# A change to a kernel

A Trainium2 kernel in raw Bass. Each change is traced through the code before it is run; then its result is given, and at the end why.

## The inputs

From the reference program:

~~~python
D_MODEL = 1024
BATCH = 1
SEQ = 1024
DEPTH = 1
CTX_LEN = 256
GRID_W = 64
CHUNK = 64
EPS = 1e-6
GLA_HEADS = 4
GLA_DK = 64
GLA_DV = 128
GLA_INNER = GLA_HEADS * GLA_DV
GLA_RANK = 16
GLA_GATE_NORM = 16.0
SSD_HEADS = 8
SSD_P = 64
SSD_N = 64
SSD_GROUPS = 2
SSD_INNER = SSD_HEADS * SSD_P
SSD_CONV_DIM = SSD_INNER + 2 * SSD_GROUPS * SSD_N
CONV_K = 3
D_MIX = GLA_INNER + SSD_INNER
D_FF = -(-8 * D_MODEL // (3 * 256)) * 256
PROJ_SIZES = (GLA_HEADS * GLA_DK, GLA_HEADS * GLA_DK, GLA_INNER, GLA_INNER, 2 * GLA_RANK,
              SSD_INNER, SSD_CONV_DIM, 2 * SSD_HEADS)
D_IN_PROJ = sum(PROJ_SIZES)
PROJ_SPLITS = tuple(int(s) for s in np.cumsum(PROJ_SIZES)[:-1])
DEPTH_2 = 2
N_META = 16
POOL_WIDTH = D_MODEL // 2
POOL_WINDOWS = (2, 4, 8, 16)
POOL_GROUPS = len(POOL_WINDOWS)
POOL_GROUP_DIM = POOL_WIDTH // POOL_GROUPS
N_HEADS = 8
QK_NOPE_DIM = 64
QK_ROPE_DIM = 32
QK_HEAD_DIM = QK_NOPE_DIM + QK_ROPE_DIM
V_HEAD_DIM = 64
MLA_WIDTH = N_HEADS * V_HEAD_DIM
def setup_inputs(seed=0):
    out = dict(first_inputs(seed))
    for name, value in second_inputs(seed + 1).items():
        if name != "x":
            out[name + "_2"] = value
    return out
def setup_inputs(seed=0):
    import zlib
    import numpy as np
    out = dict(_drawn_inputs(seed))
    spreads = {}
    factors = {'ctx': 2.94,
     'c_ctx': 4.583,
     'conv_b': 5.998,
     'gla_bg_f': 3.611,
     'gla_bg_b': 3.731,
     'meta_tokens_2': 6.7,
     'norm_gain_2': 8.0,
     'pool_scale_2': 8.0,
     'q_a_norm_gain_2': 8.0,
     'kv_a_norm_gain_2': 8.0,
     'w_q_b_2': 3.538,
     'q_norm_gain_2': 8.0,
     'k_norm_gain_2': 8.0}
    for name, (base, spread) in spreads.items():
        noise = np.random.default_rng([zlib.crc32(name.encode()), seed]).standard_normal(out[name].shape)
        drawn = base * np.exp(spread * noise) if base else spread * noise
        out[name] = __import__('jax').numpy.asarray(drawn.astype(out[name].dtype))
    for name, factor in factors.items():
        out[name] = (out[name] * factor).astype(out[name].dtype)
    return out
~~~

## The kernel

This version passes the check below. Parts that the changes do not touch are left out, as marked.

~~~python
import concourse.bass as bass
from concourse import mybir
from contextlib import ExitStack
ALU = mybir.AluOpType
ACT = mybir.ActivationFunctionType
AX = mybir.AxisListType
F32 = mybir.dt.float32
F32R = mybir.dt.float32r
BF16 = mybir.dt.bfloat16
I32 = mybir.dt.int32
NCTX, NLAT, NT = 256, 1024, 1280
NM = 16
L2 = NLAT + NM
NTB = 9
# ... lines 15 to 27 left out
UNITS = {
# ... lines 29 to 45 left out
    for k, nk, c, n in UNITS[name]:
# ... lines 47 to 59 left out
ROWS = {}
# ... lines 61 to 71 left out
    def up(self, *step, by=1):
        self.n += by
        if step:
            self.mark(*step)
        return self.sem, by
    def mark(self, *step):
        assert step not in self.said, step
        self.said.add(step)
        self.at[step] = self.n
# ... lines 81 to 90 left out
        self.engine, self.ins = engine, ins
    def then_inc(self, sem, by):
        if self.ins is not None:
            self.ins.then_inc(sem, by)
        self.engine.last = (sem, self.engine.raised.get(sem.num, 0) + by)
        self.engine.raised[sem.num] = self.engine.last[1]
class Engine:
    def __init__(self, e=None):
        self.e, self.seen, self.raised, self.last = e, {}, {}, None
    def wait_ge(self, sem, v):
        if v > self.seen.get(sem.num, 0):
            self.seen[sem.num] = v
            if self.e is not None:
                self.e.wait_ge(sem, v)
# ... lines 105 to 108 left out
    def matmul(self, out, w, x, start, stop):
        return Issued(self, self.e and self.e.matmul(out, w, x, start=start, stop=stop, skip_group_check=True))
    def transpose(self, out, a, ident):
        return Issued(self, self.e and self.e.transpose(out, a, ident))
    def activation(self, out, a, func, scale=1.0, bias=None):
        e = self.own()
        if bias is None:
            return Issued(self, e and e.activation(out, a, func, scale=scale))
        return Issued(self, e and e.activation(out, a, func, bias=bias, scale=scale))
# ... lines 118 to 157 left out
        self.ins = ins
    def then_inc(self, sem, by):
        if self.ins is not None:
            self.ins.then_inc(sem, by)
class Banks:
    def __init__(self):
        self.of = {}
# ... lines 165 to 167 left out
    def take(self, key, count, *step, n=1, align=1, among=range(8)):
        ring = tuple(among)
        k = self.k.get(ring, 0) % len(ring)
        while k + n > len(ring) or k % align:
            k = (k + 1) % len(ring)
        self.k[ring] = k + n
        b = ring[k]
        self.of[key] = b
        free = [self.leave[b + i] for i in range(n) if self.leave[b + i] is not None]
        for i in range(n):
            self.leave[b + i] = (count, step)
        return b, [c[s] for c, s in free]
class Weights:
    NS, NH = 3, 4
    def __init__(self, S, H, L, land, hi, lo, aps):
        self.S, self.H, self.L, self.land, self.hi, self.lo, self.aps = S, H, L, land, hi, lo, aps
        self.seq, self.half, self.by, self.last, self.count = [], [], {}, {}, 0
# ... lines 185 to 188 left out
    def take(self, key, name, i, raw, count, *step):
        u = self.u
        self.u += 1
        if u == len(self.seq):
            self.seq.append((name, i, raw))
            self.half.append(self.count)
            self.count += not raw
        assert self.seq[u] == (name, i, raw)
        self.last[key] = u
        self.by[u] = (count, step)
        return u
# ... lines 200 to 202 left out
    def staged(self, u):
        k, nk, c, n = self.shape(u)
        return self.S[:, u % self.NS, 0:nk * n]
    def halves(self, u):
        k, nk, c, n = self.shape(u)
        return [x[:, self.half[u] % self.NH, 0:nk * n] for x in (self.H, self.L)]
    def used(self, u):
        count, step = self.by[u]
# ... lines 211 to 216 left out
def sp_weights(e, W, upto):
    while W.sp_u <= min(upto, len(W.seq) - 1):
# ... lines 219 to 221 left out
        k, nk, c, n = UNITS[name][i]
# ... lines 223 to 231 left out
def act_weights(e, W, upto):
    while W.hi_u <= min(upto, len(W.seq) - 1):
        u = W.hi_u
        W.hi_u += 1
        if W.seq[u][2]:
            continue
        e.wait_ge(*W.land[u % W.NS][u])
        v = W.half_before(u)
        if v is not None:
            e.wait_ge(*W.used(v))
        e.copy(W.halves(u)[0], W.staged(u)).then_inc(*W.hi.up(u))
def dve_weights(e, W, upto):
    while W.lo_u <= min(upto, len(W.seq) - 1):
        u = W.lo_u
        W.lo_u += 1
        if W.seq[u][2]:
            if W.seq[u][0] == "wm" and W.seq[u][1] >= 16:
                W.rows(e, W.seq[u][1])
            continue
        hi, lo = W.halves(u)
        v = W.half_before(u)
        if v is not None:
            e.wait_ge(*W.used(v))
# ... lines 255 to 261 stand in the diff
        k1, nk, c, w = UNITS[name][i]
        u = W.take(key, name, i, False, done, "unit", W.u)
# ... lines 264 to 287 stand in the diff
            if 0 <= i - k < n:
                yield k, i - k, i
# ... lines 290 to 297 left out
def mixer(K):
    nc, I, W, bank, psum, C, R, P = K.nc, K.I, K.W, K.bank, K.psum, K.C, K.R, K.P
# ... lines 300 to 306 left out
    with ExitStack() as fk:
        fk.enter_context(nc.sbuf_tensor("below_halves", [128, 23312], F32))
        hh = fk.enter_context(nc.sbuf_tensor("hh", [128, 8, 512], F32R))
        hl = fk.enter_context(nc.sbuf_tensor("hl", [128, 8, 512], F32R))
    with ExitStack() as fk:
        fk.enter_context(nc.sbuf_tensor("below_junk", [128, 14608], F32))
# ... lines 313 to 315 left out
    def cut(x, off, shape):
        n = 1
        for d_ in shape:
            n *= d_
        x = x[:, off:off + n]
        if len(shape) == 2:
            return x.rearrange("p (a b) -> p a b", b=shape[1])
        if len(shape) == 3:
            return x.rearrange("p (a b c) -> p a b c", b=shape[1], c=shape[2])
        if len(shape) == 4:
            return x.rearrange("p (a b c d) -> p a b c d", b=shape[1], c=shape[2], d=shape[3])
        return x
# ... lines 328 to 356 left out
    with ExitStack() as fk:
        fk.enter_context(nc.sbuf_tensor("below_outputs", [128, 16640], F32))
        K.yhl = [[fk.enter_context(nc.sbuf_tensor(f"y{ch}_{n}", [128, 8, 512], F32R)) for n in ("hi", "lo")]
# ... lines 360 to 377 left out
        c0 = ROWS["c"][0]
# ... lines 379 to 383 left out
        c0 = ROWS["c"][0]
# ... lines 385 to 399 left out
        A = smod.act
# ... lines 401 to 416 left out
        D = smod.dve
# ... lines 418 to 437 left out
        todo = [("norm", ch + 1, s) for s in NORM] if ch < 2 else [("conv", *c) for c in CONV]
        heads = 6 if ch else 5
        n = [0]
        def tick():
            n[0] += 1
            k = 1 if ch < 2 else 0 if n[0] <= heads else 2
            out, todo[:k] = todo[:k], []
            return out
# ... lines 446 to 464 left out
    W.rows = late_row
    def pe_root(e, ch):
        N = chunks[ch][2]
        b, free = bank.take(("root", ch), sproj.act, "root", ch)
# ... lines 469 to 473 left out
        T, A, D = sssd.pe, sssd.act, sssd.dve
# ... lines 475 to 495 left out
        T, A, D = sssd.pe, sssd.act, sssd.dve
# ... lines 497 to 513 left out
        T, A, D = sssd.pe, sssd.act, sssd.dve
# ... lines 515 to 534 left out
        T, D, A = sproj.pe, sproj.dve, sproj.act
        pe_root(e, 0)
        for ch, (src, s0, N, base) in enumerate(chunks):
# ... lines 538 to 542 left out
            def rhs(ci, k):
                return hh[:, k, 0:N], hl[:, k, 0:N], D["lo", ch, k]
# ... lines 545 to 583 left out
        T, D, A, G = sproj.pe, sproj.dve, sproj.act, sproj.pool
# ... lines 585 to 621 left out
        for ch, (src, s0, N, base) in enumerate(chunks):
# ... lines 623 to 669 left out
        T, D, A = sproj.pe, sproj.dve, sproj.act
# ... lines 671 to 723 left out
        for ch, (src, s0, N, base) in enumerate(chunks):
# ... lines 725 to 747 left out
        T, D, A, G = sproj.pe, sproj.dve, sproj.act, sproj.pool
# ... lines 749 to 756 left out
        for ch, (src, s0, N, base) in enumerate(chunks):
# ... lines 758 to 788 left out
        T, D = sgla.pe, sgla.dve
# ... lines 790 to 796 left out
        T, A, D = sgla.pe, sgla.act, sgla.dve
# ... lines 798 to 807 left out
        T, A, D, G = sssd.pe, sssd.act, sssd.dve, sssd.pool
# ... lines 809 to 903 left out
        T, A, D = sgla.pe, sgla.act, sgla.dve
# ... lines 905 to 910 left out
        e.activation(w, w, ACT.Exp, scale=-1.0).then_inc(*A.up())
# ... lines 912 to 918 left out
        T, A, D, G = sssd.pe, sssd.act, sssd.dve, sssd.pool
# ... lines 920 to 963 left out
        T, A, D = sgla.pe, sgla.act, sgla.dve
# ... lines 965 to 972 left out
        T, A, D, G = sssd.pe, sssd.act, sssd.dve, sssd.pool
# ... lines 974 to 993 left out
                e.tensor_copy(dst, ps).then_inc(*D.up("st", n))
# ... lines 995 to 999 left out
                e.tensor_tensor(dst, dst, ps, ALU.add).then_inc(*D.up("st", n))
# ... lines 1001 to 1080 left out
        T, A, D, G = sssd.pe, sssd.act, sssd.dve, sssd.pool
# ... lines 1082 to 1110 left out
        D = sssd.dve
# ... lines 1112 to 1122 left out
        T, A, D = sgla.pe, sgla.act, sgla.dve
# ... lines 1124 to 1149 left out
        T, A, D = sgla.pe, sgla.act, sgla.dve
# ... lines 1151 to 1169 left out
        T, A, D = sgla.pe, sgla.act, sgla.dve
# ... lines 1171 to 1203 left out
        lo, s = q4 * 512, n % 2
# ... lines 1205 to 1219 left out
        T, A, D, G = sgla.pe, sgla.act, sgla.dve, sgla.pool
        b, free = bank.take(("yo", j), D, "yo", j, n=2, align=2, among=(4, 5) if j < 4 else (4, 5, 6, 7))
# ... lines 1222 to 1237 left out
        T, A, D = sgla.pe, sgla.act, sgla.dve
# ... lines 1239 to 1247 left out
        T, A, D = sgla.pe, sgla.act, sgla.dve
# ... lines 1249 to 1258 left out
        T, A, D = sgla.pe, sgla.act, sgla.dve
        b, free = bank.take(("turn", j), D, "out", j, among=(6, 7) if j < 4 else (2, 3))
# ... lines 1261 to 1271 left out
        (hi, lo), y = out_halves(j)
        e.wait_ge(*sgla.pe["turn", j])
        e.activation(hi, y, ACT.Copy, scale=P["glan"]).then_inc(*sgla.act.up("out", j))
    def dve_out(e, j):
        (hi, lo), y = out_halves(j)
# ... lines 1277 to 1292 left out
        T, A, D, G = sgla.pe, sgla.act, sgla.dve, sgla.pool
# ... lines 1294 to 1325 left out
        T, A, D, G = sgla.pe, sgla.act, sgla.dve, sgla.pool
# ... lines 1327 to 1340 left out
        T, A, D, G = sgla.pe, sgla.act, sgla.dve, sgla.pool
# ... lines 1342 to 1360 left out
        T, A, D, G = sgla.pe, sgla.act, sgla.dve, sgla.pool
# ... lines 1362 to 1403 left out
        T, A, D, G = sgla.pe, sgla.act, sgla.dve, sgla.pool
# ... lines 1405 to 1421 left out
        D = sgla.dve
# ... lines 1423 to 1425 left out
        for c, last in ((ogd[0], 2), (ogd[1], 3)):
# ... lines 1427 to 1430 left out
        for c, last in ((ogd[0], 6), (ogd[1], 7)):
# ... lines 1432 to 1468 left out
class Norm:
    def __init__(self, key, st, x, N, A, dst, sq4, rs, ready, nch=1, have=False, kt=8, dim=1024, free=(),
                 late=(), by_two=None):
        self.by_two = by_two
        self.key, self.st, self.x, self.N, self.A, self.dst, self.sq4, self.rs = key, st, x, N, A, dst, sq4, rs
        self.ready, self.nch, self.have, self.kt, self.dim, self.free, self.late = ready, nch, have, kt, dim, free, late
    def squares(self):
        return [("sq", self, j) for j in range(self.kt // 2)]
    def scales(self):
        return [("sc", self, k) for k in range(self.kt)]
    def steps(self, *gaps):
        a, b, c = gaps or (0, 0, 0)
        out = [("load", self.key, 0)]
        if not self.have:
            out += a * GAP + self.squares() + b * GAP + [("root", self, 0)] + c * GAP + [("rec", self, 0)]
        return out + self.scales()
def pe_norm(e, n, bank, psum, ones):
    T, A, D = n.st.pe, n.st.act, n.st.dve
    w = n.N // n.nch
    for c in range(n.nch):
        b, free = bank.take(("root", n.key, c), A, "root", n.key, c)
# ... lines 1490 to 1494 left out
def act_norm(e, what, n, k, bank, psum, eps):
    T, A, D = n.st.pe, n.st.act, n.st.dve
# ... lines 1497 to 1503 left out
    if what == "root":
        w = n.N // n.nch
        for c in range(n.nch):
            e.wait_ge(*T["root", n.key, c])
            e.activation(n.rs[:, c * w:(c + 1) * w], psum[:, bank.of["root", n.key, c], 0:w], ACT.Sqrt,
                         scale=1.0 / n.dim, bias=eps).then_inc(*A.up("root", n.key, c))
def dve_norm(e, what, n, k):
    T, A, D = n.st.pe, n.st.act, n.st.dve
# ... lines 1512 to 1517 left out
    elif what == "rec":
        for c in range(n.nch):
            e.wait_ge(*A["root", n.key, c])
        e.reciprocal(n.rs, n.rs).then_inc(*D.up("rec", n.key))
    elif what == "sc":
        for c, s in (*n.ready, *n.late):
            e.wait_ge(*c[s])
        if not n.have:
            e.wait_ge(*D["rec", n.key])
        e.scalar_tensor_tensor(n.dst[:, k], n.x[:, k], n.A[:, k:k + 1], n.rs, ALU.mult, ALU.mult).then_inc(
            *D.up("sc", n.key, k))
# ... lines 1529 to 1543 stand in the diff
    else:
# ... lines 1545 to 1551 stand in the diff
    if h.B is None:
        e.tensor_tensor(h.lo[:, k], h.src[:, k], hi, ALU.subtract).then_inc(*D.up("lo", h.key, k))
    else:
        e.scalar_tensor_tensor(h.lo[:, k], h.src[:, k], h.B[:, k:k + 1], hi, ALU.add, ALU.subtract).then_inc(
            *D.up("lo", h.key, k))
class Beside:
    def __init__(self, run):
        self.todo, self.run = [], run
    def tick(self, n=1):
        for _ in range(n):
            if self.todo:
                self.run(self.todo.pop(0))
    def flush(self):
        self.tick(len(self.todo))
def blocks(K):
    nc, I, W, bank, psum, C, R, P = K.nc, K.I, K.W, K.bank, K.psum, K.C, K.R, K.P
# ... lines 1568 to 1571 left out
    U, HT, HC = 4160, 520, 260
# ... lines 1573 to 1582 left out
    sout, sffn, slay = K.sout, K.sffn, K.slay
# ... lines 1584 to 1594 left out
    def y_half(ch, k):
        hi, lo = K.yhl[ch]
        ready = K.sgla.dve["out", 4 * ch + 3] if k < 4 else K.h_ssd[ch](k - 4)
        return hi[:, k], lo[:, k], ready
    def residual(key, st, ch, col, dst, sq4, ready, free, by_two=None):
# ... lines 1600 to 1616 left out
    n_pre = [Norm(("pre", ch), sout, xc, 512, aff[:, 3, :], nx[ch], sqf if ch else v(0, 4, 512), rs2[:, 0:512],
                  last_of(sout, ("post", ch)),
                  free=[(sout.pe, ("root", ("post", 1), 0))] if ch else [(K.sgla.dve, ("lo", ("y", 1), 3))],
# ... lines 1620 to 1626 stand in the diff
                      [(sout.pe, ("root", ("pre", 1), 0))])
    n_in = [Norm(("in", 0, 0), sffn, w0, HT, P["ng2_0"], w0, v(8, 4, HT, off=1024), rsl[:, 0:HT],
                 [(wld, ("w", 0))], nch=2, free=[(sffn.pe, ("root", ("end", 0), 0))])]
    h_in = [Halves(("in", 0, 0), sffn, v(4, 8, HT, dt=F32R), v(0, 8, HT, dt=F32R), w0,
                   lambda k: [(sffn.dve, ("sc", ("in", 0, 0), k))], [(sffn.pe, (("wu", 1, 21), 0))])]
    n_end1 = residual("end", sffn, 1, 4, w1, v(7, 4, 512), [*DOWN[1], (xld, ("r", 1))],
# ... lines 1633 to 1638 left out
    FFN0 = [("xload", ("x", 1), 0)] + n_post[1][1] + n_pre[1].steps() + [("angles", 0, 0)]
    FFN1 = [("xload", ("r", 0), 0)] + n_end0[1] + n_in[0].steps() + [("xload", ("r", 1), 0)]
# ... lines 1641 to 1659 stand in the diff
                dve_half(e, h, k)
    def step_of(q, e):
# ... lines 1662 to 1702 left out
    def pe_out(e, bs):
        for ch in range(2):
            for m in range(8):
                pe_gemm(e, W, bank, psum, ("wo", ch, m), "wo", [m], lambda ci, k: y_half(ch, k), 1, 512, sout.pe, sout.act,
                        among=range(8) if ch else (0, 1))
                bs.todo += OUT1[m] if ch else OUT0[m]
                bs.flush()
    def act_out(e, bs):
        T, A, D = sout.pe, sout.act, sout.dve
        for ch in range(2):
            for m in range(8):
                key = ("wo", ch, m)
                act_weights(e, W, W.last[key] + 2)
                e.wait_ge(*T[key, 0])
# ... lines 1717 to 1730 stand in the diff
        e.dma_start(XR[:, :, 0:NM], I["metaT"].rearrange("(k p) t -> p k t", p=128)).then_inc(
            *metad.up("in", by=16))
        bs.todo += [("store", ("post", 0), 0)]
        bs.flush()
    def dve_angles(e):
        D = sout.dve
# ... lines 1737 to 1740 left out
        e.tensor_tensor(pf, pf, P["padd"], ALU.add).then_inc(*D.up())
# ... lines 1742 to 1759 left out
    def pe_ffn(e, bs, ch, mid):
        T, A, D = sffn.pe, sffn.act, sffn.dve
        h = hf[ch]
        for part, (k0, nk) in enumerate(PARTS):
# ... lines 1764 to 1770 left out
            if part == 2:
                mid()
# ... lines 1773 to 1779 stand in the diff
        for part, (k0, nk) in enumerate(PARTS):
            for k in range(nk):
# ... lines 1782 to 1792 left out
                if k == 0 and part:
                    e.wait_ge(*T[("wd", ch, part - 1, 7), 0])
                elif k == 0 and ch:
                    e.wait_ge(*T["half"])
                e.wait_ge(*D[("wu", ch, m), 0])
# ... lines 1798 to 1801 left out
            for m in range(8):
                key = ("wd", ch, part, m)
                act_weights(e, W, W.last[key] + 2)
# ... lines 1805 to 1811 stand in the diff
            for k in range(nk):
                m = k0 + k
# ... lines 1814 to 1818 left out
                e.wait_ge(*T[("wu", ch, m), 0])
                e.tensor_tensor(g, g, psum[:, bank.of[("wu", ch, m), 0], :], ALU.mult).then_inc(
# ... lines 1821 to 1826 left out
            for m in range(8):
                key = ("wd", ch, part, m)
                dve_weights(e, W, W.last[key] + 2)
                if part:
# ... lines 1831 to 1833 left out
                    else:
# ... lines 1835 to 1848 stand in the diff
            e.wait_ge(*xst["post", 0])
            e.wait_ge(*sout.dve["sc", ("pre", 0), 7])
            e.dma_start(xc, XT[:, :, 512:1024]).then_inc(*xld.up(*n, by=16))
        elif what == "xload" and n == ("r", 0):
            e.wait_ge(*xst["post", 1])
            e.wait_ge(*sout.dve["sc", ("pre", 1), 7])
            e.dma_start(xc, XR[:, :, NM:NM + 512]).then_inc(*xld.up(*n, by=16))
        elif what == "xload":
            e.wait_ge(*xst["end", 0])
            e.dma_start(xc, XR[:, :, NM + 512:L2]).then_inc(*xld.up(*n, by=16))
# ... lines 1859 to 1880 left out
        m.upl, m.oT, m.cqk, m.krow = v(8, 4, L2), v(o_, 4, L2), v(cr0, 8, L2), ar[0:32, (3, 1)[l] * U:(3, 1)[l] * U + L2]
        m.wx = v((1, 5)[l], 8, HT)
        m.h2, m.l2 = v(4, 8, HT, dt=F32R), v((0, 6)[l], 8, HT, dt=F32R)
        m.pa, m.sq = v(o_, 2, L2), ar[:, o_ * U + 2 * L2:o_ * U + 2 * L2 + 1280]
# ... lines 1885 to 1890 left out
        free = NTB * 520
# ... lines 1892 to 1904 left out
        m.yh, m.yl, m.mgd = v(kr0, 8, HT, dt=F32R), v(cr0, 8, HT, dt=F32R), v(7, 8, HT)
# ... lines 1906 to 1908 left out
    M = [lay(0), lay(1)]
    S0, S1 = slay
    n_in1 = [Norm(("next", 1, 0), S0, M[0].wg[1], HT, P["ng2_1"], M[0].wg[1], M[0].ring, rsl[:, 0:HT], [(wld, ("next", 1, 0))],
                  nch=2, free=[]),
             Norm(("next", 1, 1), S1, M[1].wx, HT, P["ng2_1"], M[1].wx, v(7, 4, HT), rsl[:, HT:2 * HT],
                  [(wld, ("next", 1, 1))], nch=2, free=[(S0.dve, ("lo", ("mg", 0, 1), 7)), (S0.act, ("hi", ("mg", 0, 1), 7))])]
    h_first = [h_in[0], Halves(("next", 1, 0), S0, M[0].hg, M[0].lg, M[0].wg[1],
                               lambda k: [(S0.dve, ("sc", ("next", 1, 0), k))],
                               [(S0.pe, (("gate", 0, 1, 7, 1), 1))])]
# ... lines 1918 to 1925 stand in the diff
        for k0, kt, dim, g in ((0, 6, 768, f"qa_{l}"), (6, 2, 256, f"kva_{l}")):
            x = M[l].cqk[:, k0:k0 + kt, hs]
# ... lines 1928 to 1932 left out
    LORA = [[n_lora(l, half) for half in range(2)] for l in range(2)]
# ... lines 1934 to 1936 left out
    h_again = [[Halves(("again", l, half), slay[l], M[l].hg, M[l].lg, M[l].wg[half],
                       lambda k, l=l, half=half: [(slay[l].dve, ("sc", ("again", l, half), k))],
                       [(slay[l].pe, ("s", HALF))] if half == 0 else [(slay[l].pe, (("gate", l, 0, 7, 1), 1))])
# ... lines 1940 to 1946 stand in the diff
    def layer_load(e, n):
        what, l, half = n
        S, m = slay[l], M[l]
        stored_before(e, l, 8 * half if what == "next" and l == 1 else None)
        if n == ("next", 1, 0):
            e.wait_ge(*S0.act["hi", ("again", 0, 1), 7])
            e.wait_ge(*S0.dve["lo", ("again", 0, 1), 7])
            e.dma_start(M[0].wg[1], XR[:, :, 0:HT]).then_inc(*wld.up(*n, by=16))
# ... lines 1955 to 1969 left out
    def before_lay(l):
        if l == 0:
            return [(sffn.pe, "end")]
        return [(S0.pe, "end"), (S0.act, "end"), (S0.dve, "end")]
# ... lines 1974 to 1994 stand in the diff
        T, A, D = slay[l].pe, slay[l].act, slay[l].dve
        bs.todo += LAYER[l]
        m = M[l]
        for half in range(2):
            h = h_first[l] if half == 0 else h_second[l]
            def rhs(ci, k):
# ... lines 2001 to 2007 stand in the diff
        T.mark("in", l)
        b, free = bank.take(("krt", l), D, "krt")
        for f in free:
            e.wait_ge(*f)
        e.wait_ge(*A[("kr", l, 1), 1])
# ... lines 2013 to 2017 left out
        T, A, D = slay[l].pe, slay[l].act, slay[l].dve
# ... lines 2019 to 2022 left out
        for half in range(2):
# ... lines 2024 to 2037 left out
        T, A, D = slay[l].pe, slay[l].act, slay[l].dve
        bs.todo += LAYER[l]
        for half in range(2):
# ... lines 2041 to 2051 left out
    def pool_step(e, l, g, d, k):
        S, m = slay[l], M[l]
        G = S.pool
        src = m.upl[:, g, :] if k == 0 else m.pa[:, (k - 1) % 2, :]
# ... lines 2056 to 2065 left out
    def pool_end(e, l, g, wnd):
        S, m = slay[l], M[l]
        D, G = S.dve, S.pool
        u, src, other = m.upl[:, g, :], m.pa[:, g % 2, :], m.pa[:, (g + 1) % 2, 0:wnd]
# ... lines 2070 to 2072 left out
        e.scalar_tensor_tensor(u[:, wnd:L2], src[:, wnd:L2], 1.0 / wnd, u[:, wnd:L2], ALU.mult,
                               ALU.subtract).then_inc(*D.up("mixed", g))
    PAIRS = ((4, 5), (6, 7), (0, 1), (2, 3))
    ITEMS = [(pr, h, i) for pr, (a, b_) in enumerate(PAIRS) for j in range(NTB) for h, i in ((a, j), (b_, NTB - 1 - j))]
    NI, PER = len(ITEMS), 2 * NTB
    SCORE_BANKS, TURN_BANKS, SUM_BANKS = (0, 1, 2, 3), (4, 5), (6, 7)
# ... lines 2079 to 2082 left out
    def after_qk(l):
        return n_again[l][0].steps() + h_again[l][0].steps()
# ... lines 2085 to 2094 stand in the diff
                    b, free = bank.take(("kv", l, t, g), D, "v", t, g)
                    for f in free:
                        e.wait_ge(*f)
                    if t == 0:
                        e.wait_ge(*wkd[l])
                        for half in range(2):
                            for k0, kt, gn in ((0, 6, f"qa_{l}"), (6, 2, f"kva_{l}")):
                                e.wait_ge(*D["sc", (gn, half), kt - 1])
# ... lines 2103 to 2120 left out
            else:
                X = m.qt[0:n, t % 2]
                e.wait_ge(*D["x", t])
                for c in range(4):
                    b, free = bank.take(("xT", l, t, c), A, "xT", t, c)
                    for f in free:
                        e.wait_ge(*f)
                    for h in range(4):
# ... lines 2129 to 2146 stand in the diff
            if s == 0:
                beside_pairs(bs, r)
            pr, h, i = ITEMS[it]
            n, J = rows_of(i), i * 128 + rows_of(i)
            if s == 0:
# ... lines 2152 to 2155 left out
                for c in range(nb):
                    w = min(512, J - c * 512)
# ... lines 2158 to 2163 stand in the diff
                    b, free = bank.take(("pt", l, it, hb), D if hb else A, "pt", it, hb, among=TURN_BANKS)
                    for f in free:
# ... lines 2166 to 2195 left out
    def act_att(e, bs, l):
        S, m = slay[l], M[l]
        T, A, D, G = S.pe, S.act, S.dve, S.pool
        e.wait_ge(*T["krt"])
        for half in range(2):
            e.wait_ge(*T["root", (f"kva_{l}", half), 1])
        for s, t, r in stages(NTB, 2):
# ... lines 2203 to 2224 left out
            else:
                if t == 0:
                    e.wait_ge(*D["gains"])
                for c in range(4):
                    e.wait_ge(*T["xT", t, c])
                    src = psum[0:96, bank.of["xT", l, t, c], :].rearrange("p (h x) -> p h x", x=128)[:, :, 0:n]
                    if c < 2:
                        e.copy(m.qT[:, c * 4:c * 4 + 4, tk], src).then_inc(*A.up("xT", t, c))
                    else:
# ... lines 2234 to 2246 stand in the diff
                beside_pairs(bs, r)
            pr, h, i = ITEMS[it]
            n, J = rows_of(i), i * 128 + rows_of(i)
            if s == 0:
                b, nb = bank.of["s", l, it], (J + 511) // 512
                e.wait_ge(*D["max", it])
                if it >= 2:
# ... lines 2254 to 2259 stand in the diff
                if it >= 3:
                    e.wait_ge(*T["pv", it - 3])
# ... lines 2262 to 2275 left out
    def dve_att(e, bs, l):
        S, m = slay[l], M[l]
        T, A, D, G = S.pe, S.act, S.dve, S.pool
# ... lines 2279 to 2294 left out
        e.tensor_tensor(krt[:, :, 16:32], t1[:, :, 16:32], t2[:, :, 0:16], ALU.add).then_inc(*D.up("kr"))
# ... lines 2296 to 2301 left out
        for t in range(NTB):
# ... lines 2303 to 2336 left out
            e.tensor_tensor(X[:, 0:8, 64:96], r1, r2, ALU.add).then_inc(*D.up("x", t))
            bs.tick(2)
# ... lines 2339 to 2345 stand in the diff
            pr, h, i = ITEMS[it]
            n, J = rows_of(i), i * 128 + rows_of(i)
            if s == 0:
                b, nb = bank.of["s", l, it], (J + 511) // 512
# ... lines 2350 to 2355 stand in the diff
                if it >= 3:
# ... lines 2357 to 2368 left out
    def pool_att(e, bs, l):
        S, m = slay[l], M[l]
        T, A, D, G = S.pe, S.act, S.dve, S.pool
# ... lines 2372 to 2389 left out
    def beside2(l, half):
        out = []
# ... lines 2392 to 2398 stand in the diff
            return h_again[l][1].steps()
        return h_first[1].steps() if l == 0 else []
    def pe_lay2(e, bs, l, half):
        S, m = slay[l], M[l]
        T, A, D = S.pe, S.act, S.dve
        h = h_again[l][half]
        def cut(x, k, ci):
            return x[:, k, ci * HC:(ci + 1) * HC]
        def rhs(ci, k):
            return cut(m.hg, k, ci), cut(m.lg, k, ci), h(k)
# ... lines 2409 to 2422 left out
        bs.todo += beside3(l, half)
# ... lines 2424 to 2430 stand in the diff
        S, m = slay[l], M[l]
        T, A, D = S.pe, S.act, S.dve
# ... lines 2433 to 2438 left out
        for z, u0, o in ZG:
            for k in range(4):
                key = ("z", l, half, z, k)
                act_weights(e, W, W.last[key] + 2)
                for ci in range(2):
# ... lines 2444 to 2446 left out
                    e.activation(m.gb[:, gn % 4, :], psum[:, bank.of[key, ci], 0:HC], ACT.Silu).then_inc(*A.up(key, ci))
                    gn += 1
                for ci in range(2):
                    cs = slice(ci * HC, (ci + 1) * HC)
                    e.wait_ge(*D["yg", l, half, z, k, ci])
                    e.copy(m.yh[:, o + k, cs], m.gb[:, (gn - 2 + ci) % 4, :]).then_inc(*A.up("yh", l, half, z, k, ci))
                bs.tick()
        for k in range(8):
# ... lines 2455 to 2460 stand in the diff
                        e.wait_ge(*D[("up", l, half, k - 1, 1), ci])
                    e.activation(m.gcs[:, z, ci, :], psum[:, bank.of[key, ci], 0:HC], ACT.Sigmoid).then_inc(
                        *A.up(key, ci))
                bs.tick()
# ... lines 2465 to 2471 stand in the diff
            bs.tick()
# ... lines 2473 to 2475 left out
    def dve_lay2(e, bs, l, half):
        S, m = slay[l], M[l]
        T, A, D = S.pe, S.act, S.dve
# ... lines 2479 to 2483 left out
        for z, u0, o in ZG:
            src = m.oT if z else m.upl
            for k in range(4):
                key = ("z", l, half, z, k)
                dve_weights(e, W, W.last[key] + 2)
                for ci in range(2):
# ... lines 2490 to 2492 left out
                    e.tensor_tensor(g, g, src[:, k, ts], ALU.mult).then_inc(*D.up("yg", l, half, z, k, ci))
                for ci in range(2):
                    cs = slice(ci * HC, (ci + 1) * HC)
                    e.wait_ge(*A["yh", l, half, z, k, ci])
                    e.tensor_tensor(m.yl[:, o + k, cs], m.gb[:, (gn + ci) % 4, :], m.yh[:, o + k, cs].bitcast(F32),
                                    ALU.subtract).then_inc(*D.up("yl", l, half, z, k, ci))
# ... lines 2499 to 2501 left out
        for k in range(8):
# ... lines 2503 to 2508 stand in the diff
                    g, cs = m.gcs[:, z, ci, :], slice(ci * HC, (ci + 1) * HC)
                    e.wait_ge(*T[key, ci])
                    e.wait_ge(*A[("gate", l, half, k, z), ci])
                    if z == 0:
                        e.tensor_tensor(g, g, psum[:, bank.of[key, ci], 0:HC], ALU.mult).then_inc(*D.up(key, ci))
                    else:
                        e.tensor_tensor(g, g, psum[:, bank.of[key, ci], 0:HC], ALU.mult).then_inc(*D.up())
# ... lines 2516 to 2522 stand in the diff
            dve_weights(e, W, W.last[key] + 2)
# ... lines 2524 to 2533 left out
    def pool_lay2(e, bs, l, half):
        S, m = slay[l], M[l]
        T, A, D = S.pe, S.act, S.dve
# ... lines 2537 to 2616 left out
def build(nc, I, OUT, stop=0):
# ... lines 2618 to 2624 left out
    with ExitStack() as root:
# ... lines 2626 to 2630 left out
        def sb(name, shape, dt=F32):
            return root.enter_context(nc.sbuf_tensor(name, shape, dt))
# ... lines 2633 to 2788 left out
~~~

## The check

Each version is built for the chip and then run in the instruction-level simulator with its race detector on. The run must end, and the outputs must be finite and agree with the reference within bounds. A version can fail by a data race, a semaphore race, a deadlock, NaN or inf, wrong values, a read of memory that it has not written, or a refusal by the build. The simulator fills memory that was never written with NaN and refuses most reads of bytes that still belong to an earlier tile.

## Change 1, to the kernel above

~~~diff
--- before.py
+++ after.py
@@ -255,7 +255,7 @@
         e.wait_ge(*W.land[u % W.NS][u])
         e.wait_ge(*W.hi[u])
         e.tensor_tensor(lo, W.staged(u), hi.bitcast(F32), ALU.subtract).then_inc(*W.lo.up(u))
-def pe_gemm(e, W, bank, psum, key, name, units, rhs, nch, N, done, count, M=128, among=range(8)):
+def pe_gemm(e, W, bank, psum, key, name, units, rhs, nch, N, done, count, M=128, among=range(8), each=False, cuts=None):
     bs = [bank.take((key, ci), count, key, ci, among=among) for ci in range(nch)]
     k0 = UNITS[name][units[0]][0]
     for n, i in enumerate(units):
@@ -264,24 +264,31 @@
         wh, wl = [x.rearrange("p (k n) -> p k n", k=nk) for x in W.halves(u)]
         e.wait_ge(*W.hi[u])
         e.wait_ge(*W.lo[u])
-        for ci, (b, free) in enumerate(bs):
-            o = psum[0:M, b, 0:N]
-            if n == 0:
-                for f in free:
-                    e.wait_ge(*f)
-            for k in range(nk):
-                xh, xl, *ready = rhs(ci, k1 - k0 + k)
-                for r in ready:
-                    e.wait_ge(*r)
-                e.matmul(o, wh[:, k, :], xh, n == 0 and k == 0, False)
-                e.matmul(o, wh[:, k, :], xl, False, False)
-                ins = e.matmul(o, wl[:, k, :], xh, False, n == len(units) - 1 and k == nk - 1)
-            if ci < nch - 1:
-                ins.then_inc(*done.up())
-            else:
-                ins.then_inc(*done.up("unit", u))
-            if n == len(units) - 1:
-                done.mark(key, ci)
+        for ka, kb in zip(cuts or (0, nk), (cuts or (0, nk))[1:]):
+            for ci, (b, free) in enumerate(bs):
+                o = psum[0:M, b, 0:N]
+                if n == 0 and ka == 0:
+                    for f in free:
+                        e.wait_ge(*f)
+                for k in range(ka, kb):
+                    xh, xl, *ready = rhs(ci, k1 - k0 + k)
+                    for r in ready:
+                        e.wait_ge(*r)
+                    e.matmul(o, wh[:, k, :], xh, n == 0 and k == 0, False)
+                    e.matmul(o, wh[:, k, :], xl, False, False)
+                    ins = e.matmul(o, wl[:, k, :], xh, False, n == len(units) - 1 and k == nk - 1)
+                    if each and ci == nch - 1 and k < nk - 1:
+                        ins.then_inc(*done.up("row", key, k))
+                if kb < nk:
+                    continue
+                if ci < nch - 1:
+                    ins.then_inc(*done.up())
+                else:
+                    ins.then_inc(*done.up("unit", u))
+                if n == len(units) - 1:
+                    done.mark(key, ci)
+                    if each and ci == nch - 1:
+                        done.mark("row", key, nk - 1)
 def stages(n, s):
     for i in range(n + s - 1):
         for k in range(s):
@@ -1529,15 +1536,15 @@
 GAP = [("gap", None, 0)]
 class Halves:
     def __init__(self, key, st, hi, lo, src, ready, free, B=None):
-        self.key, self.st, self.hi, self.lo, self.src, self.ready, self.free, self.B = (
-            key, st, hi, lo, src, ready, free, B)
+        self.key, self.st, self.hi, self.lo, self.src, self.ready, self.B = key, st, hi, lo, src, ready, B
+        self.room = free if callable(free) else lambda k: free
     def steps(self):
         return [("half", self, k) for k in range(8)]
     def __call__(self, k):
         return self.st.dve["lo", self.key, k]
 def act_half(e, h, k):
     A = h.st.act
-    for c, s in (*h.ready(k), *h.free):
+    for c, s in (*h.ready(k), *h.room(k)):
         e.wait_ge(*c[s])
     if h.B is None:
         e.copy(h.hi[:, k], h.src[:, k]).then_inc(*A.up("hi", h.key, k))
@@ -1545,7 +1552,7 @@
         e.activation(h.hi[:, k], h.src[:, k], ACT.Identity, bias=h.B[:, k:k + 1]).then_inc(*A.up("hi", h.key, k))
 def dve_half(e, h, k):
     A, D = h.st.act, h.st.dve
-    for c, s in (*h.ready(k), *h.free):
+    for c, s in (*h.ready(k), *h.room(k)):
         e.wait_ge(*c[s])
     e.wait_ge(*A["hi", h.key, k])
     hi = h.hi[:, k].bitcast(F32)
@@ -1620,7 +1627,7 @@
                   by_two=pair_of(sout, ("post", ch)), late=[(sout.act, ("sq", ("pre", ch), 3))])
              for ch in range(2)]
     hf = [Halves(f"f{ch}", sout, fh, fl, nx[ch], lambda k, ch=ch: [(sout.dve, ("sc", ("pre", ch), k))],
-                 [(sout.pe, (("wo", 1, 7), 0))] if ch == 0 else [(sffn.pe, (("wu", 0, 21), 0))],
+                 [(sout.pe, (("wo", 0, 7), 0))] if ch == 0 else [(sffn.pe, (("wu", 0, 21), 0))],
                  B=mod[:, 24:32]) for ch in range(2)]
     DOWN = [[(sffn.dve, (("wd", ch, 2, 7), 0))] for ch in range(2)]
     n_end0 = residual("end", sffn, 0, 4, xc, sqf, [*DOWN[0], (xld, ("r", 0))],
@@ -1641,19 +1648,21 @@
     LAY0 = [("wmeta", 0, 0), ("root", n_end1[0], 0)] + 2 * GAP + [("rec", n_end1[0], 0)]
     LAY0 += added(n_end1[0], "end", 1, w1, n_in[1]) + 4 * GAP + [("root", n_in[1], 0), ("rec", n_in[1], 0)]
     LAY0 += n_in[1].scales()
-    END1 = [x for s in n_end1[0].squares() for x in (*GAP, s)]
+    sq = n_end1[0].squares()
+    END1 = [sq[0], sq[1], sq[2], *GAP, *GAP, *GAP, sq[3]]
     OUT1 = [[("root", n_post[0][0], 0), ("rec", n_post[0][0], 0)]]
     OUT1[0] += added(n_post[0][0], "post", 0, xc, n_pre[0])[0:2]
     OUT1 += [added(n_post[0][0], "post", 0, xc, n_pre[0])[a:b] for a, b in ((2, 7), (7, 14), (14, 21))]
-    OUT1 += [[], [("root", n_pre[0], 0), ("rec", n_pre[0], 0)], n_pre[0].scales(), []]
+    sc, hv = n_pre[0].scales(), hf[0].steps()
+    OUT1 += [[], [("root", n_pre[0], 0), ("rec", n_pre[0], 0)], sc[0:4], [x for k in range(4) for x in (hv[k], sc[4 + k])] + hv[4:]]
     OUT0 = [[] for m in range(8)]
     for m in range(6):
         OUT0[m] += [("output", "turn", m + 2)] * (m >= 2) + [("output", "product", m + 4)] * (m < 4)
     for m in range(4):
         OUT0[1 + m].append(("half", K.h_ssd[1], m))
         OUT0[(5, 5, 6, 7)[m]].append(n_post[0][0].squares()[m])
-    def half_now(e, q, h):
-        for k in range(8):
+    def half_now(e, q, h, k0=0, k1=8):
+        for k in range(k0, k1):
             if q == "act":
                 act_half(e, h, k)
             if q == "dve":
@@ -1717,14 +1726,12 @@
                 e.copy(yc[ch][:, m], psum[:, bank.of[key, 0], :]).then_inc(*A.up(key, 0))
                 bs.todo += OUT1[m] if ch else OUT0[m]
                 bs.flush()
-        half_now(e, "act", hf[0])
     def dve_out(e, bs):
         for ch in range(2):
             for m in range(8):
                 dve_weights(e, W, W.last["wo", ch, m] + 2)
                 bs.todo += OUT1[m] if ch else OUT0[m]
                 bs.flush()
-        half_now(e, "dve", hf[0])
     def pool_out(e, bs):
         e.wait_ge(*K.sgla.pe["turn", 7])
         e.dma_start(xc, XT[:, :, 0:512]).then_inc(*xld.up("x", 0, by=16))
@@ -1773,7 +1780,7 @@
             for m in range(8):
                 pe_gemm(e, W, bank, psum, ("wd", ch, part, m), "wd", [part * 8 + m],
                         lambda ci, k_: (uh[:, k_], ul[:, k_], D["ul", ch, k0 + k_]), 1, 512, T, A if part == 0 else D)
-                bs.tick()
+                bs.tick(2 if part == 2 else 1)
         T.mark("end" if ch else "half")
     def act_ffn(e, bs, ch, mid):
         T, A, D = sffn.pe, sffn.act, sffn.dve
@@ -1805,7 +1812,7 @@
                 if part == 0:
                     e.wait_ge(*T[key, 0])
                     e.copy(yc[ch][:, m], psum[:, bank.of[key, 0], :]).then_inc(*A.up(key, 0))
-                bs.tick()
+                bs.tick(2 if part == 2 else 1)
     def dve_ffn(e, bs, ch, mid):
         T, A, D = sffn.pe, sffn.act, sffn.dve
         for part, (k0, nk) in enumerate(PARTS):
@@ -1835,14 +1842,13 @@
                         e.wait_ge(*D[("wd", ch, 1, m), 0])
                     e.tensor_tensor(yc[ch][:, m], yc[ch][:, m], psum[:, bank.of[key, 0], :], ALU.add).then_inc(
                         *D.up(key, 0))
-                bs.tick()
+                bs.tick(2 if part == 2 else 1)
     def ffn(q, f, e, bs):
         for ch in range(2):
             bs.todo += FFN1 if ch else FFN0
             def mid():
                 bs.flush()
-                half_now(e, q, h_in[0] if ch else hf[1])
-                bs.todo += END1 if ch else []
+                bs.todo += (h_in[0] if ch else hf[1]).steps() + (END1 if ch else [])
             f(e, bs, ch, mid)
     def pool_moves(e, what, n):
         if what == "xload" and n == ("x", 1):
@@ -1918,8 +1924,8 @@
     h_second = [Halves(("in", l, 1), slay[l], M[l].h2, M[l].l2, M[l].wx,
                        (lambda k: [(sffn.dve, ("sc", ("in", 0, 1), k))]) if l == 0 else
                        (lambda k: [(S1.dve, ("sc", ("next", 1, 1), k))]),
-                       [(slay[l].pe, (("kr", l, 0), 1))]) for l in range(2)]
-    LAYER = [LAY0, n_in1[1].steps(7, 4, 0)]
+                       lambda k, l=l: [(slay[l].pe, ("row", ("kr", l, 0), k))]) for l in range(2)]
+    LAYER = [LAY0, n_in1[1].steps(9, 6, 0)]
     def n_lora(l, half):
         hs = slice(half * HT, (half + 1) * HT)
         out = []
@@ -1940,7 +1946,8 @@
                 for half in range(2)] for l in range(2)]
     h_mg = [[Halves(("mg", l, half), slay[l], M[l].yh, M[l].yl, M[l].mgd,
                     lambda k, l=l, half=half: [(slay[l].dve, (("up", l, half, k, 1), 1))],
-                    [(slay[l].pe, (("up", l, half, 7, 1), 1))]) for half in range(2)] for l in range(2)]
+                    lambda k, l=l, half=half: [(slay[l].pe, (("up", l, half, 7, k // 4), 1))])
+             for half in range(2)] for l in range(2)]
     POOLS = [[s for g, wnd in enumerate((2, 4, 8, 16)) for s in
               [("poolstep", (l, g, 1 << k, k), 0) for k in range(g + 1)] + [("poolend", (l, g, wnd), 0)]]
              for l in range(2)]
@@ -1974,21 +1981,26 @@
     def gemm1(l, half):
         return ([(("c", l, half, m), 8 + m) for m in range(8)] + [(("u", l, half, m), m) for m in range(4)] +
                 [(("kr", l, half), 0)])
+    def lora_steps(l, half):
+        q_, kv_ = LORA[l][half]
+        out = q_.squares() + kv_.squares() + 4 * GAP + [("root", q_, 0), ("root", kv_, 0)]
+        return out + [("rec", q_, 0), ("rec", kv_, 0)] + q_.scales() + kv_.scales()
     def rounds(l, half, e, bs, q, do):
         for n, (key, i) in enumerate(gemm1(l, half)):
+            if (n, half, q) == (12, 0, "act"):
+                half_now(e, q, h_second[l])
             do(key, i)
             if n == 7:
                 if q == "act":
                     slay[l].act.mark("tail", l, half)
+            if (n, half) == (7, 1):
+                bs.todo += lora_steps(l, 1)
             bs.tick(4)
-            if n == 7:
-                q_, kv_ = LORA[l][half]
-                bs.todo += q_.squares() + kv_.squares() + 2 * GAP + [("root", q_, 0), ("root", kv_, 0)]
-                bs.todo += [("rec", q_, 0), ("rec", kv_, 0)] + q_.scales() + kv_.scales()
         if half == 0:
-            while any(s[0] == "sc" and s[1].key in (("in", 0, 1), ("next", 1, 1)) for s in bs.todo):
-                bs.tick()
-            half_now(e, q, h_second[l])
+            assert not any(s[0] == "sc" and s[1].key in (("in", 0, 1), ("next", 1, 1)) for s in bs.todo)
+            if q != "act":
+                half_now(e, q, h_second[l])
+            bs.todo += lora_steps(l, 0)
         else:
             bs.flush()
     def pe_lay1(e, bs, l):
@@ -2001,7 +2013,7 @@
                 return h.hi[:, k, ci * HC:(ci + 1) * HC], h.lo[:, k, ci * HC:(ci + 1) * HC], h(k)
             def do(key, i):
                 if key[0] == "kr":
-                    pe_gemm(e, W, bank, psum, key, f"wk_{l}", [i], rhs, 2, HC, T, A, M=32)
+                    pe_gemm(e, W, bank, psum, key, f"wk_{l}", [i], rhs, 2, HC, T, A, M=32, each=True)
                 else:
                     pe_gemm(e, W, bank, psum, key, f"w2_{l}", [i], rhs, 2, HC, T, A)
             rounds(l, half, e, bs, "pe", do)
@@ -2085,10 +2097,37 @@
     def beside_pairs(bs, r):
         if r > HALF + 4:
             bs.tick()
+    PG_COLS = ((0, 348), (348, 694), (694, L2))
+    def pe_pg(e, l, groups):
+        S, m = slay[l], M[l]
+        T, A, D = S.pe, S.act, S.dve
+        if groups[0] == 0:
+            u = W.take(("pg", l), f"pg_{l}", 0, True, T, "pgu")
+            e.wait_ge(*W.land[u % W.NS][u])
+        wp = W.staged(W.last["pg", l]).rearrange("p (g n) -> p g n", g=4)
+        for g in groups:
+            e.wait_ge(*D["mixed", g])
+            for c, (c0, c1) in enumerate(PG_COLS):
+                b, free = bank.take(("pg", l, g, c), A, "pg", g, c, among=range(8) if g < 2 else SUM_BANKS)
+                for f in free:
+                    e.wait_ge(*f)
+                e.matmul(psum[:, b, 0:c1 - c0], wp[:, g, :], m.upl[:, g, c0:c1], True, True).then_inc(*T.up("pg", g, c))
+        if groups[-1] == 3:
+            T.mark("pgu")
+    def act_pg(e, l, groups):
+        S, m = slay[l], M[l]
+        T, A = S.pe, S.act
+        for g in groups:
+            for c, (c0, c1) in enumerate(PG_COLS):
+                e.wait_ge(*T["pg", g, c])
+                e.activation(m.upl[:, g, c0:c1], psum[:, bank.of["pg", l, g, c], 0:c1 - c0], ACT.Copy,
+                             scale=P[f"ps_{l}"][:, g:g + 1]).then_inc(*A.up("pg", g, c))
     def pe_att(e, bs, l):
         S, m = slay[l], M[l]
         T, A, D, G = S.pe, S.act, S.dve, S.pool
         for s, t, r in stages(NTB, 2):
+            if (s, t) == (1, NTB - 1):
+                pe_pg(e, l, (0,))
             n, tk = rows_of(t), slice(t * 128, t * 128 + rows_of(t))
             if s == 0:
                 for g in range(2):
@@ -2129,18 +2168,8 @@
                         ins = e.transpose(psum[0:96, b, h * 128:h * 128 + n], X[:, c * 4 + h, :], C["ident"][0:n, 0:n])
                     ins.then_inc(*T.up("xT", t, c))
         T.mark("qkv", l)
+        pe_pg(e, l, (1,))
         bs.flush()
-        u = W.take(("pg", l), f"pg_{l}", 0, True, T, "pgu")
-        wp = W.staged(u).rearrange("p (g n) -> p g n", g=4)
-        e.wait_ge(*W.land[u % W.NS][u])
-        for g in range(4):
-            e.wait_ge(*D["mixed", g])
-            for c, (c0, c1) in enumerate(((0, 348), (348, 694), (694, L2))):
-                b, free = bank.take(("pg", l, g, c), A, "pg", g, c)
-                for f in free:
-                    e.wait_ge(*f)
-                e.matmul(psum[:, b, 0:c1 - c0], wp[:, g, :], m.upl[:, g, c0:c1], True, True).then_inc(*T.up("pg", g, c))
-        T.mark("pgu")
         bs.todo += after_qk(l)
         e.wait_ge(*A["xT", NTB - 1, 3])
         for s, it, r in stages(NI, 4):
@@ -2158,6 +2187,8 @@
                     e.matmul(psum[0:n, b + c, 0:w], m.qT[:, h, i * 128:i * 128 + n], m.kT[h // 4][:, h % 4, c * 512:c * 512 + w],
                              True, c < nb - 1)
                 e.matmul(psum[0:n, b + nb - 1, w - n:w], IDB[:, 0:n], NEGS[:, 0:n], False, True).then_inc(*T.up("s", it))
+                if it == 1:
+                    pe_pg(e, l, (2, 3))
             elif s == 1:
                 e.wait_ge(*A["p", it])
                 for hb, blocks_ in enumerate(turns_of(i)):
@@ -2234,13 +2265,7 @@
                         e.activation(m.kT[c - 2][:, :, tk], src, ACT.Copy, scale=m.kcol).then_inc(*A.up("xT", t, c))
         bs.flush()
         e.wait_ge(*T["qkv", l])
-        act_weights(e, W, W.last["pg", l] + 2)
-        for g in range(4):
-            for c, (c0, c1) in enumerate(((0, 348), (348, 694), (694, L2))):
-                e.wait_ge(*T["pg", g, c])
-                e.activation(m.upl[:, g, c0:c1], psum[:, bank.of["pg", l, g, c], 0:c1 - c0], ACT.Copy,
-                             scale=P[f"ps_{l}"][:, g:g + 1]).then_inc(*A.up("pg", g, c))
-        act_weights(e, W, W.last["pg", l] + 4)
+        act_pg(e, l, (0, 1))
         bs.todo += after_qk(l)
         for s, it, r in stages(NI, 4):
             if s == 0:
@@ -2254,6 +2279,10 @@
                     e.wait_ge(*T["turned", it - 2])
                 e.activation(m.pm[0:n, it % 2, 0:J], psum[0:n, b:b + nb, :].rearrange("p a b -> p (a b)")[:, 0:J],
                              ACT.Exp, bias=m.nmx[0:n, it % 4:it % 4 + 1]).then_inc(*A.up("p", it))
+                if it == 1:
+                    act_pg(e, l, (2, 3))
+                if it == PER:
+                    act_weights(e, W, W.last["pg", l] + 4)
             elif s == 1:
                 b = bank.of["pt", l, it, 0]
                 e.wait_ge(*T["pt", it, 0])
@@ -2339,7 +2368,6 @@
         bs.flush()
         bs.todo += after_qk(l)
         e.wait_ge(*T["qkv", l])
-        dve_weights(e, W, W.last["pg", l] + 4)
         for s, it, r in stages(NI, 4):
             if s == 0:
                 beside_pairs(bs, r)
@@ -2350,6 +2378,8 @@
                 e.wait_ge(*T["s", it])
                 e.tensor_reduce(m.nmx[0:n, it % 4:it % 4 + 1], psum[0:n, b:b + nb, :].rearrange("p a b -> p (a b)")[:, 0:J],
                                 ALU.max, negate=True).then_inc(*D.up("max", it))
+                if it == PER:
+                    dve_weights(e, W, W.last["pg", l] + 4)
             elif s == 1 and 4 <= i < 8:
                 w = (i - 3) * 128
                 e.wait_ge(*T["pt", it, 1])
@@ -2392,7 +2422,7 @@
         if half == 0:
             out += n_again[l][1].steps()
         elif l == 0:
-            out += n_in1[0].steps(0, 1, 0)
+            out += n_in1[0].steps(8, 6, 4)
         return out
     def beside3(l, half):
         if half == 0:
@@ -2424,7 +2454,7 @@
         g = h_mg[l][half]
         for k in range(8):
             pe_gemm(e, W, bank, psum, ("wo2", l, half, k), f"wo_{l}", [k],
-                    lambda ci, k_: (cut(m.yh, k_, ci), cut(m.yl, k_, ci), g(k_)), 2, HC, T, D)
+                    lambda ci, k_: (cut(m.yh, k_, ci), cut(m.yl, k_, ci), g(k_)), 2, HC, T, D, cuts=(0, 4, 8) if k == 0 else None)
             bs.tick()
         bs.flush()
     def act_lay2(e, bs, l, half):
@@ -2455,6 +2485,8 @@
             for z in range(2):
                 key = ("gate", l, half, k, z)
                 act_weights(e, W, W.last[key] + 2)
+                if (k, z) == (7, 1):
+                    half_now(e, "act", h_mg[l][half], 0, 4)
                 for ci in range(2):
                     e.wait_ge(*T[key, ci])
                     if k:
@@ -2465,7 +2497,7 @@
                 act_weights(e, W, W.last["up", l, half, k, z] + 2)
                 bs.tick()
         bs.flush()
-        half_now(e, "act", h_mg[l][half])
+        half_now(e, "act", h_mg[l][half], 4)
         bs.todo += beside3(l, half)
         for k in range(8):
             act_weights(e, W, W.last["wo2", l, half, k] + 2)
@@ -2503,6 +2535,8 @@
             for z in range(2):
                 dve_weights(e, W, W.last["gate", l, half, k, z] + 2)
                 bs.tick()
+                if (k, z) == (7, 1):
+                    half_now(e, "dve", h_mg[l][half], 0, 4)
                 key = ("up", l, half, k, z)
                 dve_weights(e, W, W.last[key] + 2)
                 for ci in range(2):
@@ -2516,7 +2550,7 @@
                         e.tensor_tensor(m.mgd[:, k, cs], m.gcs[:, 0, ci, :], g, ALU.add).then_inc(*D.up(key, ci))
                 bs.tick()
         bs.flush()
-        half_now(e, "dve", h_mg[l][half])
+        half_now(e, "dve", h_mg[l][half], 4)
         bs.todo += beside3(l, half)
         for k in range(8):
             key = ("wo2", l, half, k)
~~~

### Trace

**Step 1. Inventory, in diff order.**
- `pe_gemm` gains `each` (a PE increment per row of the last chunk) and `cuts` (row ranges outside the chunk loop).
- `Halves.free` becomes `room(k)`. `act_half` and `dve_half` use it.
- `hf[0]` waits for `("wo", 0, 7)` instead of `("wo", 1, 7)`. Its halves move into `OUT1[7]`.
- `END1` is reordered. `half_now` gets `k0, k1`.
- FFN part 2 ticks twice per m. The mid halves become queue steps.
- `h_second` is released row by row from kr, and ACT converts it before the kr evacuation.
- `h_mg` is released by `k // 4`.
- `lora_steps` move.
- The pg matmuls split into groups 0, 1 and (2, 3), with banks 6 and 7 for the last two. The weight prefetch for pg+4 moves to `it == PER`.
- `n_in1` gaps change, and the lay2 halves split 0..3 and 4..7 with `cuts=(0, 4, 8)`.

**Step 2. `pe_gemm` with cuts.** `zip((0,4,8),(4,8))` gives (0,4), (4,8). Chunk 0 runs rows 0..3 in its bank, chunk 1 does the same in another bank, then both resume. Does the interleaving disturb an open group? Each ci has its own `bank.take`, two adjacent takes on a ring of eight, so the two starts fall in different banks. The Trainium skill's PSUM page limits a start flag's clearing to one 2 KiB bank. `n == 0 and ka == 0` puts the free waits before the first write. `kb < nk: continue` leaves one increment per chunk. The unit table is left out; `wo_` is read with rows `k_` 0..7, which fits nk = 8.

**Step 3. `each`.** For kr with nk 8, rows 0..6 of ci = 1 increment and mark `("row", key, k)`. Row 7 uses `up("unit", u)` and then marks row 7 at the same count. Keys differ by l and half, so `assert step not in self.said` holds. When row k of ci = 1 completes, row k of ci = 0 has completed too: the TensorE page says matmuls start and complete in program order. All c and u gemms precede it.

**Step 4. Rows of `h_second`.** For l = 0, h2 is `v(4, 8, HT)` and l2 is `v(0, 8, HT)`, exactly the hi and lo of `h_in[0]`, so row k replaces row k. For l = 1 the placement of `M[0].hg` and `lg` is left out; it stays open.

**Step 5. Can ACT stall at n == 12?** ACT needs "sc" rows 0..7 of the second half before it reaches the kr evacuation and any weight halves issued there. DVE's kr turn may wait for such a half. So the scales must be issued by the tick after n = 11, stricter than the new assert. By then 12 × 4 = 48 steps ran. `added` has slices up to 21. `LAY0` is then 1 + 1 + 2 + 1 + 21 + 4 + 2 + 8 = 40. `LAYER[1]` is 1 + 9 + 4 + 6 + 1 + 1 + 8 = 30. Both fit. Leftovers: `h_in` 8 plus END1 7 is 15, against 8 × 2 = 16 ticks; before layer 1 the output loop ends in `bs.flush()` in the PE code. PE's kr gemm needs its own weight halves, which a +2 lookahead would issue during n = 10; that line in the lay1 loops is left out.

**Step 6. FFN and out.** In END1, m = 0..3 run the eight halves, m = 4 runs sq0 and sq1, m = 5 runs sq2 and a gap, m = 6 two gaps, m = 7 sq3. With pairs 2j, 2j+1 every square follows its rows: sq2 after row 5, sq3 after row 7. In `OUT1[7]`, half k precedes scale 4+k, and halves 0..3 need scales issued at m = 6; halves 4..7 come last. ACT's half waits on DVE's earlier scale, and DVE's half on ACT's earlier hi: no cycle. Does fh/fl overlap `yhl[1]`, still read by `("wo", 1, 7)`? The address is left out, so this stays open.

**Step 7. Lora.** Half 0 steps number 4 + 4 + 2 + 2 + 8 = 20, finished by n = 4 of half 1. Half 1 steps are queued at n = 7 after `act.mark("tail", ...)`, and the ticks after n = 7 to 11 finish them. The relative order of the two sets is unchanged. Their scratch address is not printed in full.

**Step 8. pg group 0.** `stages(9, 2)` reaches (1, 8) at i = 9, after every stage 0, so the printed order keeps the raw unit in its sequence. It takes three banks, the last tile's xT four more, so xT of tile 8 does not reuse the pg banks. Group 1 takes three: its second and third come back to group 0 banks and wait for ACT. ACT reaches `act_pg(e, l, (0, 1))` after its flush and `T["qkv"]`, which PE marks before `pe_pg(e, l, (1,))`. Could ACT's flush wait for PE steps behind PE's later flush? The pool steps shown are Pool and DVE work; what else is queued is left out. `D["mixed", 0]` is in DVE's ticks or flush, none of which printed needs PE to pass group 1.

**Step 9. Groups 2 and 3.** At it = 1 PE issues six takes over banks 6 and 7. The third waits for the first evacuation. ACT runs p(0), p(1), then `act_pg(e, l, (2, 3))`. These need max 0 and 1, whose scores PE issued earlier. Stage 1 of item 0 comes after (0, 1) on all queues, so no cycle forms. Does attention overwrite `m.pa`, which shares `oT`? PE waits for mixed 3 before any stage 1, and DVE issues max 0 only after its flush of the mixing. `m.upl` columns are overwritten by ACT only after the matmul of those columns: `e.wait_ge(*T["pg", g, c])`.

**Step 10. Prefetch.** The pg slot is held until `T.mark("pgu")`, after group 3 at it = 1. At it = 18 ACT issues p(18), then weights; DVE issues max 18, then its weights. p(18) needs max 18, which is already ahead. The lo halves then wait for the hi ones. Staging of pg+4 needs lo of pg+1, which DVE does first. It closes.

**Step 11. `h_mg`.** ACT at (7, 1) waits for `up(7, 0)` and for mgd rows 0..3, finished at k ≤ 3. DVE converts them before its up(7, 1) evacuation, whose release PE does not need for up(7, 0). Rows 0..3 must belong to z = 0; `ZG` and the up gemm are left out, while `o + k` with k 0..3 shows two groups of four rows. Rows 4..7 still wait for `up(7, 1)`.

**Step 12. Gaps.** `steps(8, 6, 4)` is 33 steps, against 8 + 32 ticks. The square scratch `M[0].ring` is now used later, beside the gate loop; its placement is left out.

**Step 13. Weighing.** No printed line yields a fault. The riskiest access is the early rewrite of first-half rows, closed by the `("row", ("kr", l, 0), k)` wait; the pg evacuation over two banks closes through ACT's matching position at it = 1. Unseen overlays (fh/fl, ring, hg) leave a possible race. The forecast is a pass.

Verdict before the run: it passes the check (chance of passing: 74 in 100).

### Result

The version passed the check.

## Why change 1 passed

A near version deadlocked:

~~~text
DeadlockException: Deadlock detected!
simulate(): machine quiescent with 19 timeline(s) still parked — deadlock:
  Core 0: PE waits for ACT, ACT waits for PE.
  Core 0: PE is stuck at I-8429 (Matmult, kernel.py:110): layer0_act (Sem131) is 175 and must be >= 176. ACT I-23985 (Activation, kernel.py:116) would add 1, but comes 1 instruction after I-23984, where ACT is stuck; 349 more instructions would add to it.
  Core 0: ACT is stuck at I-23984 (EventSemaphore, just before kernel.py:116): layer0_pe (Sem130) is 152 and must be >= 154. PE I-8429 (Matmult, kernel.py:110) would add 1, but PE is stuck at it; 461 more instructions would add to it.
[cut]
~~~

From that version to this one:

~~~diff
--- before.py
+++ after.py
@@ -2168,6 +2168,6 @@
                         ins = e.transpose(psum[0:96, b, h * 128:h * 128 + n], X[:, c * 4 + h, :], C["ident"][0:n, 0:n])
                     ins.then_inc(*T.up("xT", t, c))
+        T.mark("qkv", l)
         pe_pg(e, l, (1,))
-        T.mark("qkv", l)
         bs.flush()
         bs.todo += after_qk(l)
~~~

The riskiest spot is `pe_pg(e, l, (1,))`. Group 0 takes three banks, tile 8's transposes four and group 1 three more, ten takes on a ring of eight, so group 1's second and third matmuls reuse group 0's first two banks. `for f in free` makes them wait for ACT's evacuation of group 0, which starts in `act_pg(e, l, (0, 1))`, behind `e.wait_ge(*T["qkv", l])`. The passing code marks `T.mark("qkv", l)` before group 1, so ACT's target is already covered by the transposes.

The near version marks it after group 1's three increments. PE stood at 152 with ACT waiting for 154: 151 before group 1, one matmul done, three demanded. PE's second matmul needed `layer0_act` 176 from 175, and the increment it lacked was ACT's next instruction, likely the evacuation of group 0's first columns. The deciding rule comes from the code: `mark` records the count at the point where it is called, and `take` returns the last user's release. The message confirms the cycle.

The trace in hindsight. The forecast was right. Step 8 decided it: it counted three, four and three takes, saw group 1's "second and third come back to group 0 banks", and closed this with the mark placed before `pe_pg(e, l, (1,))`. The near run confirms that reading. Steps 4, 6, 7, 11 and 12 leaned on left-out placements or lines (`M[0].hg`, fh/fl against `yhl[1]`, the lora scratch, `ZG` and the up gemm, `M[0].ring`), and step 5 on an unseen weight lookahead. The pass settles these doubts for the simulator only; no chip run is shown.

To carry over. When a matmul group moves next to a phase mark, count bank takes round the ring; if the group reuses a bank whose evacuation waits behind that mark, the mark must record a count reached before the group's first blocked matmul.
